# A change to a kernel

A Trainium2 kernel in Tile. Each change is traced through the code before it is run; then its result is given, and at the end why.

## The inputs

From the reference program:

~~~python
D_MODEL = 1024
BATCH = 1
SEQ = 512
DEPTH = 2
DEC_BATCH = 8
DEC_SEQ = 8
PAST_LEN = 4096
PAGE_SIZE = 128
GLA_H = 4
GLA_DK = 32
GLA_DV = 64
GLA_WIDTH = GLA_H * GLA_DV
GLA_GATE_RANK = 16
GLA_GATE_TEMP = 16.0
GLA_CHUNK = 16
RET_H = 4
RET_DK = 64
RET_DV = 64
RET_WIDTH = RET_H * RET_DV
RET_CHUNK = 64
ROPE_BASE = 10000.0
SSD_H = 8
SSD_P = 64
SSD_WIDTH = SSD_H * SSD_P
SSD_G = 2
SSD_N = 64
SSD_CONV_W = 4
SSD_CONV_DIM = SSD_WIDTH + 2 * SSD_G * SSD_N
SSD_CHUNK = 64
D_MIX = GLA_WIDTH + RET_WIDTH + SSD_WIDTH
MOE_GROUPS = 4
MOE_PER_GROUP = 4
MOE_EXPERTS = MOE_GROUPS * MOE_PER_GROUP
MOE_TOPK = 2
MOE_FF = 256
ALPHA = (2 * DEPTH) ** 0.25
BETA = (8 * DEPTH) ** -0.25
EPS = 1e-5
IN_WIDTHS = (GLA_H * GLA_DK, GLA_H * GLA_DK, GLA_WIDTH, GLA_GATE_RANK, GLA_WIDTH,
             RET_H * RET_DK, RET_H * RET_DK, RET_WIDTH, RET_WIDTH,
             SSD_WIDTH, SSD_CONV_DIM, SSD_H)
N_IN = sum(IN_WIDTHS)
kernel_name = 'hymba_gla_ret_ssd_hmoe_step'
~~~

The reference program's inputs, by name, type and shape:

~~~text
x_prompt: float32 [1, 512, 1024]
x_sample: float32 [8, 8, 1024]
c_prompt: float32 [1, 1024]
c_sample: float32 [8, 1024]
state_gla: float32 [2, 8, 4, 32, 64]
state_ret: float32 [2, 8, 4, 64, 64]
state_ssd: float32 [2, 8, 8, 64, 64]
state_conv: float32 [2, 8, 3, 768]
w_ada: float32 [2, 1024, 6144]
b_ada: float32 [2, 6144]
w_in: float32 [2, 1024, 3096]
gla_w_gate: float32 [2, 16, 128]
gla_b_gate: float32 [2, 128]
gla_norm: float32 [2, 256]
ret_norm: float32 [2, 256]
ssd_conv_w: float32 [2, 4, 768]
ssd_conv_b: float32 [2, 768]
ssd_dt_bias: float32 [2, 8]
ssd_a_log: float32 [2, 8]
ssd_d: float32 [2, 8]
ssd_norm: float32 [2, 512]
w_out: float32 [2, 1024, 1024]
ln1_g: float32 [2, 1024]
ln1_b: float32 [2, 1024]
moe_w_group: float32 [2, 1024, 4]
moe_b_group: float32 [2, 4]
moe_w_expert: float32 [2, 1024, 16]
moe_b_expert: float32 [2, 16]
moe_w1: float32 [2, 16, 1024, 256]
moe_w3: float32 [2, 16, 1024, 256]
moe_w2: float32 [2, 16, 256, 1024]
ln2_g: float32 [2, 1024]
ln2_b: float32 [2, 1024]
~~~

## The kernel

This version passes the check below. Parts that the changes do not touch are left out, as marked.

~~~python
import math
from contextlib import ExitStack, nullcontext
import numpy as np
import concourse.bass as bass
import concourse.tile as tile
from concourse import mybir
F32 = mybir.dt.float32
F32R = mybir.dt.float32r
BF16 = mybir.dt.bfloat16
I32 = mybir.dt.int32
AF = mybir.ActivationFunctionType
ALU = mybir.AluOpType
AX = mybir.AxisListType
PSUM = bass.MemoryType.PSUM
DRAM = bass.MemoryType.DRAM
L = 2
D = 1024
KD = 8
# ... lines 19 to 23 left out
ALPHA = (2 * L) ** 0.25
EPS = 1e-5
NE = 16
NX = 4
NBLK = 3 * NE + NX
# ... lines 29 to 39 stand in the diff
LEAD, LEADS = 2, ((2, 1, 1, 1, 1), (2, 1, 1, 1, 1))
EARLY, CORDER = (0, 1), (0, 1, 4, 2, 3)
RORDER = (0, 4, 1, 2, 3)
MODS_SSD = (((0, 1), (0, 2),), ())
MODS_GLA = (((1, 0), (1, 1),), ())
# ... lines 45 to 49 left out
def _tables():
# ... lines 51 to 53 left out
    def put(name, a):
        a = np.asarray(a, np.float32)
        full = np.zeros((128,) + a.shape[1:], np.float32)
        full[: a.shape[0]] = a
        cols[name] = full.reshape(128, -1)
    same8 = (j // 8) == (i // 8)
    put("ident", np.eye(128))
    put("U", j <= i)
    put("SL", j > i)
    put("ones", np.ones((128, 128)))
    lev = []
    for half in (64, 32, 16, 8):
        blk = i // (2 * half) * (2 * half)
        ref = blk + half - 1
        right = i > ref
        lev.append(np.where(right, (j > ref) & (j <= i), (j > i) & (j <= ref)))
    put("LEV", np.stack(lev, 1))
    ref = i // 8 * 8 + 3
    put("BASE", np.where(i > ref, ((j > ref) & (j <= i)).astype(np.float32), -((j > i) & (j <= ref)).astype(np.float32)))
    put("Us", ((j <= i) & same8)[:64, :64])
    put("SLs", ((j > i) & same8)[:64, :64])
    put("m16", np.tile(((p[:, None] % 32) < 16), (1, 16)))
    i8 = np.array([8, 9, 10, 11, 12, 13, 14, 15, 24, 25, 26, 27, 28, 29, 30, 31])[None, :]
    jj = (p % 32)[:, None]
    put("m8", (jj // 16 == i8 // 16) & (jj % 16 < 8))
    i32 = np.arange(32)[None, :]
    put("mB", (jj // 8 == i32 // 8) & (jj <= i32))
    put("hm", (p[:, None] // 32) == np.arange(4)[None, :])
    put("bmask", ((p[:, None] // 8) == np.arange(8)[None, :])[:64])
# ... lines 83 to 89 left out
    put("g128", g128)
    put("g8", g8)
    put("iota4", np.tile(4.0 - np.arange(4), (128, 1)))
    put("iota16", np.tile(16.0 - np.arange(16), (128, 1)))
    rows = np.stack([np.tile((p - 127)[:, None, None], (1, 5, 2)),
                     np.tile((128 * np.arange(5)[:, None] + PL * np.arange(2) + 127 - NONE)[None], (128, 1, 1))], 3)
    put("tok", rows)
    put("off", 2 * NONE + (p[:, None] >= 64))
    put("iota384", np.tile(np.arange(384.0), (128, 1)))
    e, a = np.arange(80) % 16, np.arange(80) >= 32
    b = np.arange(16)
    put("keys", np.tile(15.0 - b + 65536.0 * np.maximum(2 - b, 0), (80, 1)))
    put("own", e[:, None] == b[None, :])
    put("ranks", np.where(a[:, None] == np.arange(32)[None, :] // 16, np.tile(np.array(RANK), 2)[None, :], -1))
# ... lines 104 to 109 stand in the diff
        offs[k] = (n, v.shape[1])
        n += v.shape[1]
    const = np.concatenate(list(cols.values()), 1)
    half = 32
    inv = (10000.0 ** (-np.arange(half) / half)).astype(np.float32)
# ... lines 115 to 130 left out
_CONST, _OFFS, _ROPE = _tables()
def build(nc, tc, a, dbg=None):
    with ExitStack() as ctx:
        _body(nc, tc, a, ctx, dbg)
def _body(nc, tc, a, ctx, dbg):
    pe, dve, act, pool, sp = nc.tensor, nc.vector, nc.scalar, nc.gpsimd, nc.sync
    def mkpool(stack, name, bufs=1, **kw):
        if kw.get("space") is None:
            kw["reuse_waits"] = "tile"
        return stack.enter_context(tc.tile_pool(name=name, bufs=bufs, **kw))
    cpool = mkpool(ctx, "const")
    psp = mkpool(ctx, "ps", 5, space=PSUM)
    psx = mkpool(ctx, "psx", 2, space=PSUM)
# ... lines 144 to 151 left out
        def tile(self, shape, dtype, name, tag=None, bufs=1):
            n, tag = math.prod(shape[1:]), tag or name
            if tag not in self.tags:
                self.tags[tag] = [self.used, n, bufs, 0]
                self.used += n * bufs
            o, m, bufs, i = self.tags[tag]
            assert n <= m and self.used <= self.t.shape[1]
            self.tags[tag][3] += 1
            v = self.t[:shape[0], o + m * (i % bufs):o + m * (i % bufs) + n]
            d = "abcd"[:len(shape) - 1]
            return v.rearrange(f"p ({' '.join(d)}) -> p {' '.join(d)}", **{c: k for c, k in zip(d[1:], shape[2:])}) if len(d) > 1 else v
    turns, held = [0], []
    def ps(cols=512, pl=None):
        if pl is None:
            turns[0] += 1
            pl = psx if turns[0] % 7 > 4 and not held else psp
# ... lines 168 to 171 left out
    nres = _OFFS["iota384"][0]
    cst = cpool.tile([128, -(-nres // 16) * 16], F32, name="cst")
    sp.dma_start(cst[:, 0:128], a["consts"][:, 0:128])
# ... lines 175 to 186 left out
    with ExitStack() as st:
        cp = mkpool(st, "cond")
# ... lines 189 to 201 left out
    def ada_steps(l, g):
        c0, turn = ((0, 0), (2048, 2), (4096, 0))[g]
        acc = pap.tile([128, 512], F32, name="ada", tag="ada")
        brow = lp.tile([128, 512], F32, name="brow", tag="brow", bufs=1)
        for q in range(4):
            o = c0 + 512 * ((q + turn) % 4)
            src = a["b_ada"][l:l + 1, o:o + 512]
            sp.dma_start(brow[32 * q:32 * q + 32], bass.AP(tensor=src.tensor, offset=src.offset, ap=[[0, 32], [1, 512]]))
        for k in range(KD):
            w = wraw.tile([128, 2048], F32, name="wada", tag="raw")
            sp.dma_start(w, a["w_ada"][l, 128 * k:128 * (k + 1), c0:c0 + 2048])
            for q in range(4):
                o = 512 * ((q + turn) % 4)
# ... lines 215 to 262 left out
        sp.dma_start(dst, bass.AP(tensor=src.tensor, offset=src.offset, ap=[[0, 128], [1, src.shape[-1]]]))
# ... lines 264 to 285 left out
        dve.tensor_scalar(yi, v.bitcast(I32), 1, None, op0=ALU.logical_shift_right)
# ... lines 287 to 297 left out
        dve.tensor_scalar(yi, v.bitcast(I32), 1, None, op0=ALU.logical_shift_right)
# ... lines 299 to 323 left out
    def tok_chunk(hT, w, t, evac):
        vh, vl = [x.rearrange("p (k n) -> p k n", k=KD) for x in w]
        n, xs = tp_(t), tsl(t)
# ... lines 327 to 525 left out
    def ssd(l, sp_, mp, norms, cv, bz, rows, dt, las, gates):
# ... lines 527 to 557 left out
        for t in ORDER:
# ... lines 559 to 658 left out
            for h in range(2):
                act.activation(y[:n, 4 * h:4 * h + 4, :],
                               gates[2 + h][:n, t, :].rearrange("p (h d) -> p h d", h=4), AF.Square,
                               accum_out=jk[:n, h:h + 1])
# ... lines 663 to 688 left out
    def gla(l, gp, q, k, v, la, lac, gates):
# ... lines 690 to 713 left out
        for t in range(4):
# ... lines 715 to 745 left out
            X = PT[t % 2]
# ... lines 747 to 832 left out
        X = gp.tile([64, 4, 64], F32, name="Xs")
# ... lines 834 to 878 left out
    def ret(l, rp, qk, v, gates):
        def norm(t, n, o):
            ov = o[:n].rearrange("p (h d) -> p h d", h=4)
            st = rp.tile([128, 4, 6], F32, name="rst", tag="rst", bufs=2)
# ... lines 883 to 895 left out
        for i, t in enumerate(ORDER):
# ... lines 897 to 925 left out
            X = rp.tile([128, 4, 128], F32, name="X", tag="X", bufs=2)
# ... lines 927 to 973 left out
            for hp in range(2):
                pu = ps()
                for h2 in range(2):
                    h = 2 * hp + h2
                    vx = rp.tile([64, 8, 64], F32, name="vx", tag="qm", bufs=1)
# ... lines 979 to 986 left out
        for h2 in range(2):
            rr = slice(64 * h2, 64 * h2 + 64)
            sp.dma_start(a["ret_p"][l, rr], S[rr, :, 64 * h2:64 * h2 + 64])
    def choose(t, lg, tp, R):
# ... lines 991 to 997 left out
        def first_max(tmp, x, m, iota):
            dve.scalar_tensor_tensor(tmp, x, m, iota[:n], op0=ALU.is_ge, op1=ALU.mult)
# ... lines 1000 to 1013 left out
    def weigh(t, tp, R, gl, gm, m1, m2):
# ... lines 1015 to 1019 left out
        act.activation(g4, gl, AF.Exp, bias=gm, accum_out=z)
# ... lines 1021 to 1026 left out
    def hot(t, R, S, c):
        n = tp_(t)
        for i in range(2):
            dve.tensor_scalar(S[i][:n, c], R["iota"][:n, c], R["rk"][:n, t, i:i + 1], None, op0=ALU.is_equal)
    def rank(t, tp, R, S, c=slice(0, 384)):
# ... lines 1032 to 1044 left out
        for i in range(2):
            dve.scalar_tensor_tensor(jk[:, i], p, -1.0, R["oh"][:n, t, i], op0=ALU.add, op1=ALU.mult, accum_out=rk[:n, t, i:i + 1])
# ... lines 1047 to 1052 left out
    def turns_of(tp, R):
        keys, own, ranks = [R["iota"][0:80, _OFFS[c][0] - nres:sum(_OFFS[c]) - nres] for c in ("keys", "own", "ranks")]
# ... lines 1055 to 1059 left out
        dve.scalar_tensor_tensor(j, key, 1.0, own, op0=ALU.mult, op1=ALU.mult, accum_out=col[:, 0:1])
        dve.scalar_tensor_tensor(j, key, col[:, 0:1], ones[0:80, 0:16], op0=ALU.is_gt, op1=ALU.mult, accum_out=col[:, 1:2])
        dve.tensor_scalar(perm, ranks, col[:, 1:2], None, op0=ALU.is_equal)
        dve.scalar_tensor_tensor(j, p, 1.0, own, op0=ALU.mult, op1=ALU.mult, accum_out=col[:, 2:3])
        return perm, col[:, 2:3]
    def counts(tp, R, tabs, perm, count):
        q = ps(256)[0:1, 0:32]
        o = _OFFS["expert"][0] - nres
        pe.matmul(q[:, 0:16], count[0:16], perm[0:16, 0:16], start=True, stop=True)
        pe.matmul(q[:, 16:32], R["iota"][0:16, o:o + 1], perm[0:16, 0:16], start=True, stop=True)
        dve.tensor_copy(tabs[2][:, NX + 3:NX + 19], q[:, 16:32])
        p = q[:, 0:16]
        b, j = tp.tile([1, 5], F32, name="bits"), tp.tile([1, 4, 16], F32, name="bitj")
        for i in range(2):
            dve.scalar_tensor_tensor(j[:, i], p, 128.0 * (i + 1), R["iota"][0:1, 465:481], op0=ALU.is_gt, op1=ALU.mult, accum_out=b[:, i + 1:i + 2])
# ... lines 1075 to 1084 stand in the diff
            for i in range(2):
                pe.matmul(p[:, 32 * j:32 * (j + 1)], S[i][:k, 128 * j:128 * (j + 1)], A[:k, i].rearrange("p a e -> p (a e)"),
                          start=(first and i + j == 0), stop=(last and i == 1), skip_group_check=True)
    def left_over(R, raw, tabs):
        used = [0]
# ... lines 1090 to 1094 left out
        iota = tl(256)
        sp.dma_start(iota, a["consts"][:, nres + 128:nres + 384])
        p = psx.tile([128, 64], F32, name="ps", tag="ps")
# ... lines 1098 to 1101 left out
        for t in ORDER:
            n = tp_(t)
            for i in range(2):
                dve.tensor_scalar(r[:n, t, i:i + 1], R["rk"][:n, t, i:i + 1], -256.0, None, op0=ALU.add)
                dve.tensor_scalar(S[i][:n], iota[:n], r[:n, t, i:i + 1], None, op0=ALU.is_equal)
            numbers(R, t, A[:n])
            place(A, S, t, p, t == ORDER[0], t == ORDER[-1])
        pc = psx.tile([128, 64], F32, name="ps", tag="ps")[:, 0:16]
# ... lines 1110 to 1114 left out
        for b in range(2):
            dve.tensor_scalar(has[:, b], pc, 384.0 + 128 * b, None, op0=ALU.is_gt)
# ... lines 1117 to 1126 left out
        sel, jk, ds, es = tl(2, 16), tl(2, 16), tl(NX), tl(NX)[0:1]
        for j in range(NX):
            dve.scalar_tensor_tensor(sel, num, j + 1.0, has, op0=ALU.is_equal, op1=ALU.mult)
            dve.scalar_tensor_tensor(jk, pv[:, :, 0], 1.0, sel, op0=ALU.mult, op1=ALU.mult, accum_out=ds[:, j:j + 1])
            dve.scalar_tensor_tensor(jk, pv[:, :, 1], 1.0, sel, op0=ALU.mult, op1=ALU.mult, accum_out=tabs[1][:, 3 * NE + j:3 * NE + j + 1])
            dve.scalar_tensor_tensor(jk[0:1], sel[0:1], 1.0, bc(C("iota16")[0:1], 1, 2), op0=ALU.mult, op1=ALU.mult, accum_out=es[:, j:j + 1])
        c = slice(3 * NE, 3 * NE + NX)
        dve.tensor_scalar(tabs[0][:, c], ds, float(NONE), None, op0=ALU.add)
        dve.tensor_scalar(es, es, -1.0, 16.0, op0=ALU.mult, op1=ALU.add)
        dve.tensor_scalar(tabs[2][:, 0:NX], es, NE - 1.0, None, op0=ALU.min)
    def expert_piece(l, e, i, w):
        nm = ("moe_w1", "moe_w3", "moe_w2")[i]
        src = a[nm][l, e] if isinstance(e, int) else a[nm][l, bass.ds(e, 1)].rearrange("o a b -> (o a) b")
        nk = 2 if i == 2 else KD
        sp.dma_start(w.rearrange("p (k n) -> p k n", k=nk), src.rearrange("(p k) n -> p k n", p=128))
    def expert_w(l, e, out):
        for i, w in enumerate(out):
            expert_piece(l, e, i, w)
        return list(out)
    class Ahead:
        def __init__(self, l):
            self.l, self.raw, self.z = l, [], []
        def load(self, i, w=None):
            c = C_SZ + 256 * i
            self.raw.append(load_w(a["w_in"][self.l, :, c:c + 256], 256, w))
        def split(self):
            self.z.append(split(self.raw.pop(0)))
    class Block:
        def __init__(self, col, tabs, scat, X, x, hid, ys, sl, pl, rows=128, plain=False):
            self.rows, self.to = rows, tabs[0][:rows, col:col + 1]
            self.col, self.tabs, self.scat, self.pl, self.plain = col, tabs, scat, pl, plain
            self.X, self.hT, self.ys, (self.sl, self.slp) = X, hid, ys, sl
            if plain:
# ... lines 1160 to 1162 left out
        def gather(self, r=None):
            r = r or slice(0, self.rows)
            self.got = pool.indirect_dma_start(out=self.X[r], out_offset=None, in_=hbuf[:, :],
                                    in_offset=bass.IndirectOffsetOnAxis(ap=self.tabs[0][r, self.col:self.col + 1], axis=0),
                                    bounds_check=NY - 1, oob_is_err=False)
        def split(self, i):
            self.w[i] = split(self.w[i])
        def turn(self):
            for h in range(2):
                p = ps(pl=self.pl)
                for k in range(4):
                    c = 512 * h + 128 * k
                    pe.transpose(p[:, 128 * k:128 * (k + 1)], self.X[:, c:c + 128], ident)
                pv = p.rearrange("p (k n) -> p k n", k=4)
                r = slice(4 * h, 4 * h + 4)
                if self.plain:
                    act.activation(self.xT[:, r], pv, AF.Copy)
                    continue
                act.activation(self.xh[:, r], pv, AF.Copy)
                dve.tensor_tensor(self.xl[:, r], pv, self.xh[:, r].bitcast(F32), op=ALU.subtract)
        def up(self, i):
            p = ps(256, self.pl)
            if self.plain:
                v = self.w[i].rearrange("p (k n) -> p k n", k=KD)
                for k in range(KD):
                    pe.matmul(p, self.xT[:, k], v[:, k], start=(k == 0), stop=(k == KD - 1))
            else:
                vh, vl = [w.rearrange("p (k n) -> p k n", k=KD) for w in self.w[i]]
                for x, v in ((self.xh, vh), (self.xh, vl), (self.xl, vh)):
                    for k in range(KD):
                        pe.matmul(p, x[:, k], v[:, k], start=(x is self.xh and v is vh and k == 0), stop=(x is self.xl and k == KD - 1))
            if i == 0:
                act.activation(self.sl, p, AF.Silu)
            else:
                dve.tensor_tensor(self.slp.rearrange("p f a -> p a f"), self.sl.rearrange("p (a f) -> p a f", f=2),
                                  p.rearrange("p (a f) -> p a f", f=2), op=ALU.mult)
        def hid(self):
            p = ps(256, self.pl)
            for f in range(2):
                pe.transpose(p[:, 128 * f:128 * (f + 1)], self.slp[:, f], ident)
            act.activation(self.hT, p.rearrange("p (f n) -> p f n", f=2), AF.Copy)
        def down(self):
            b, ys, wt = self.col, self.ys, self.tabs[1]
            v = self.w[2].rearrange("p (f n) -> p f n", f=2)
            for h in range(2):
                c = slice(512 * h, 512 * (h + 1))
                p = ps(pl=self.pl)
                for f in range(2):
                    pe.matmul(p, self.hT[:, f], v[:, f, c], start=(f == 0), stop=(f == 1))
                if h == 0:
                    act.activation(ys[:, c], p, AF.Copy, scale=wt[:, b:b + 1])
                else:
                    dve.tensor_scalar(ys[:, c], p, wt[:, b:b + 1], None, op0=ALU.mult)
        def scatter(self, r=None):
            r = r or slice(0, self.rows)
            return self.put(ybuf[:, :], self.ys[r], self.to[r], NY)
        def put(self, out, rows, to, n):
            st = pool.indirect_dma_start(out=out, in_=rows, in_offset=None,
                                         out_offset=bass.IndirectOffsetOnAxis(ap=to, axis=0),
                                         bounds_check=n - 1, oob_is_err=False)
            for o in self.scat:
                tc.declare_no_dep(st.ins, o.ins, reason="every choice of every token has its own row")
            self.scat.append(st)
            return st
    class Light(Block):
        def __init__(self, col, tabs, scat, X, x, hid, ys, sl, pl, part=0):
            super().__init__(col, tabs, scat, X, x, hid, ys, sl, pl, plain=True)
            self.part = part
            self.xT = x.rearrange("p k n -> p (k n)")[:, 512 * part:512 * part + 512].rearrange("p (k n) -> p k n", k=KD)
        def gather(self, r=None):
            if not self.part:
                return super().gather(slice(0, 64))
            pool.indirect_dma_start(out=self.X[:, 0:512], out_offset=None, in_=hbuf[:, :].rearrange("t (h c) -> (t h) c", h=2),
                                    in_offset=bass.IndirectOffsetOnAxis(ap=self.tabs[3][:, 1, self.col:self.col + 1], axis=0),
                                    bounds_check=2 * NY - 1, oob_is_err=False)
        def turn(self):
            p = ps(pl=self.pl)
            if self.part:
                for k in range(4):
                    pe.transpose(p[:, 128 * k:128 * (k + 1)], self.X[:, 128 * k:128 * (k + 1)], ident)
                act.activation(self.xT.rearrange("p (h k) n -> p k h n", h=2), p.rearrange("p (k h n) -> p k h n", k=4, h=2), AF.Copy)
                return
# ... lines 1245 to 1251 stand in the diff
                for i in range(2):
                    pe.matmul(p[64 * i:64 * i + 64], self.xT[:, k], v[i][:, k], start=(k == 0), stop=(k == KD - 1))
            sl, slp = self.sl[0:64], self.slp[0:64]
            act.activation(sl, p[0:64], AF.Silu)
            dve.tensor_tensor(slp.rearrange("p f a -> p a f"), sl.rearrange("p (a f) -> p a f", f=2),
                              p[64:128].rearrange("p (a f) -> p a f", f=2), op=ALU.mult)
        def hid(self):
            p = ps(256, self.pl)
            for f in range(2):
                pe.transpose(p[:, 64 * f:64 * (f + 1)], self.slp[0:64, f], ident[0:64, 0:64])
            act.activation(self.hT[:, :, 0:64], p[:, 0:128].rearrange("p (f n) -> p f n", f=2), AF.Copy)
        def down(self):
            v = self.w[2].rearrange("p (f n) -> p f n", f=2)
            p = ps(pl=self.pl)
            for f in range(2):
                for h in range(2):
                    pe.matmul(p[64 * h:64 * h + 64], self.hT[:, f, 0:64], v[:, f, 512 * h:512 * (h + 1)], start=(f == 0), stop=(f == 1))
            act.activation(self.ys[:, 0:512], p, AF.Copy, scale=self.tabs[4][:, self.part, self.col:self.col + 1])
        def scatter(self, r=None):
            return self.put(ybuf[:, :].rearrange("t (h c) -> (t h) c", h=2), self.ys[:, 0:512],
                            self.tabs[3][:, self.part, self.col:self.col + 1], 2 * NY)
# ... lines 1273 to 1287 left out
    def phase_a(l, S, hT, gates, sL, z):
        norms = []
        mods = [chain(*[ada_steps(*g) for g in w[l]]) for w in (MODS_SSD, MODS_GLA)]
        with ExitStack() as st:
            mp = mkpool(st, "mix", side="right")
            la, lac, dt, las, rows = decays(l, S, hT, mp, z)
            gq = mkpool(st, "gq", side="right")
            (q, k, v), steps = gla_in(S, hT, gq)
            with ExitStack() as st2:
# ... lines 1297 to 1304 left out
            with ExitStack() as st2:
# ... lines 1306 to 1314 left out
    def phase_b(l, gates, nrm, gst, slots, rqk, rv, x, R, tabs, rst, fill):
        if l == 0:
            sp.dma_start(x[0:64, 4, :], a["xs"])
            sp.dma_start(x[:, 0:4, :], a["xp"].rearrange("(t p) d -> p t d", p=128))
# ... lines 1319 to 1322 left out
        rp = mkpool(rst, "rows1")
        g1 = rp.tile([128, 2, D], F32, name="g1")
        load_mod_rows(g1, l, 0, 0)
        load_mod_rows(g1, l, 0, 1)
        wr = rp.tile([128, KD, 20], F32, name="wr")
        sp.dma_start(wr, a["wr"][l, 0])
        br = rp.tile([128, 20], F32, name="br")
        load_row(br, a["br"][l:l + 1, :])
        tp = mkpool(rst, "tB")
        R["O"], R["Os"] = rp.tile([128, NT, 16], BF16, name="O"), rp.tile([128, 16], BF16, name="Os")
        An = rp.tile([128, NT, 2, 5, 16], BF16, name="A")
# ... lines 1334 to 1341 stand in the diff
        mp = mkpool(gst, "mT", side="right")
        rtp = Views(slots)
        def load_out(j):
            w = wraw.tile([128, 2048], F32, name="wraw", tag="raw")
# ... lines 1346 to 1348 left out
        def out_turn(t, js):
            n = tp_(t)
            p = ps()
            for i, j in enumerate(js):
# ... lines 1353 to 1360 left out
        def out_part(t, turned, ws, first, mid=None):
# ... lines 1362 to 1372 left out
            for j in js[:-1]:
                for h in range(2):
                    part(pp[h], slice(512 * h, 512 * (h + 1)), j)
            for h in range(2):
                c = slice(512 * h, 512 * (h + 1))
# ... lines 1378 to 1383 left out
                else:
                    dve.scalar_tensor_tensor(x[:n, t, c], m[:n], 1.0, x[:n, t, c], op0=ALU.mult, op1=ALU.add, accum_out=sums[:n, t, h:h + 1])
# ... lines 1386 to 1389 left out
        sums = rp.tile([128, NT, 2], F32, name="sums")
        def load_rows(r):
            for i in (2, 3):
                w = rp.tile([128, D], F32, name=f"r{i}", tag=f"r{i}", bufs=1)
# ... lines 1394 to 1398 left out
        def stat(t):
# ... lines 1400 to 1405 left out
            if t != ORDER[-1]:
                dve.tensor_scalar(mu, sums[:n, t, 0:1], sums[:n, t, 1:2], -1.0 / D, op0=ALU.add, op1=ALU.mult)
                act.activation(hps[t][:n].rearrange("p k n -> p (k n)"), x[:n, t], AF.Square, bias=mu, accum_out=var)
                rsqrt1(rstd, var, tp, 1.0 / D)
            else:
                st = tp.tile([128, 2, 6], F32, name="bnst")
                mv = tp.tile([128, 2], F32, name="bnmv")
                for h in range(2):
                    dve.bn_stats(st[:n, h, :], x[:n, t, 512 * h:512 * (h + 1)])
                dve.bn_aggr(mv[:n], st[:n].rearrange("p a b -> p (a b)"))
# ... lines 1416 to 1436 left out
        def turn(t):
            n = tp_(t)
            hT = turns_[t] = tp.tile([128, KD, 128], F32, name="h2T", tag="h2T", bufs=1)
            for h in range(2):
                p = ps()
                for k in range(4):
                    c = 4 * h + k
                    src = x[:, t, 128 * c:128 * (c + 1)] if t < 4 else hps[t][:n, c]
                    pe.transpose(p[:, 128 * k:128 * k + n], src, ident[:n, :n])
                act.activation(hT[:, 4 * h:4 * h + 4, :n], p.rearrange("p (k n) -> p k n", k=4)[:, :, :n], AF.Copy)
# ... lines 1447 to 1470 left out
            wr_ = tp.tile([128, 2], F32, name="wr", tag="wr", bufs=2)[:n]
# ... lines 1472 to 1491 left out
        def rest():
# ... lines 1493 to 1498 left out
            with tc.issue_after(exp.ins):
                last.append(act.activation(tp.tile([128, 2], F32, name="jsilu"), ones[:, 0:2], AF.Silu))
        def finish(tq):
# ... lines 1502 to 1508 left out
            srci, wslot = [tabs[i][:, 0:3 * NE].rearrange("p (j e) -> p j e", j=3) for i in range(2)]
            dve.tensor_scalar(srci[:, 0, 2:], pv[:, 0, 0, 2:], float(NONE), None, op0=ALU.add)
            dve.tensor_scalar(srci[:, 1:3], pv[:, 1:3, 0], float(NONE), None, op0=ALU.add)
            act.activation(wslot, pv[:, :, 1], AF.Copy)
# ... lines 1513 to 1517 left out
            dve.tensor_scalar(tabs[3], pv[:, :, 0], 2.0, C("off"), op0=ALU.mult, op1=ALU.add)
            act.activation(tabs[4], pv[:, :, 1], AF.Copy)
# ... lines 1520 to 1534 left out
        for i, t in enumerate(ORDER):
# ... lines 1536 to 1539 left out
            if not i:
                with tc.issue_after(o.ins), tc.issue_after(cur[2].ins):
# ... lines 1542 to 1554 left out
        pt = psx.tile([128, 400], F32, name="ps", tag="ps")
        held.append(pt)
        turned = out_turn(ORDER[0], (0, 1))
        for i, t in enumerate(ORDER):
# ... lines 1559 to 1561 left out
            out_part(t, turned, ws, False, (lambda: turn((0, 1, 2)[i - 2])) if i > 1 else None)
# ... lines 1563 to 1565 left out
            if i == 2:
                chosen(0)
                turn(4)
# ... lines 1569 to 1577 left out
        turn(t)
# ... lines 1579 to 1583 left out
        dve.scalar_tensor_tensor(tabs[0][:, 0:2], pt[:, 384:386], float(NONE), tabs0, op0=ALU.add, op1=ALU.add)
        perm, count = turns_of(tp, R)
        counts(tp, R, tabs, perm, count)
        rest()
        return last, finish
    def experts(last, finish, l, x, R, tabs, slots, rqk, rv, ahead):
# ... lines 1590 to 1594 left out
        scat = []
        with ExitStack() as sE:
            third_ = mkpool(sE, "w3rd", side="right")
            ep = mkpool(sE, "ep", side="right")
            ep.tile([128, 8], F32, name="odd")
            Xm, Xx = Xs, [ep.tile([128, D], F32, name=f"X{i}") for i in range(2)]
            for X in (*Xm, Xx[1]):
                pool.memset(X, 0.0)
            xs = [ep.tile([128, KD, 128], F32R, name=f"x{c}") for c in "hl"]
            xf = ep.tile([128, KD, 128], F32, name="xf")
            hids = [ep.tile([128, 2, 128], F32, name=f"hid{i}") for i in range(4)]
            sl2 = rv.rearrange("p t d -> p (t d)")[:, D:D + 256], lp.tile([128, 2, 128], F32, name="slp2", tag="gtanh", bufs=2)
            yss = [ep.tile([128, D], F32, name=f"ys{i}") for i in range(4)]
            w3rd = third_.tile([128, 3 * 2048], F32, name="w3rd")
            w3rd = [w3rd[:, 2048 * i:2048 * (i + 1)] for i in range(3)]
            def room(b):
                return [wraw.tile([128, 2048], F32, name="wraw", tag="raw") for _ in range(3)] if b % 3 == 0 else (slots[:3], w3rd)[b % 3 - 1][:]
            def aside(b):
                if 2 <= b < 2 + NT:
# ... lines 1614 to 1620 stand in the diff
                    for i in range(2):
                        ahead.load(i, w3rd[i])
                if b == NE - 2:
                    o = _OFFS["iota256"][0]
                    src = lp.tile([128, 4, 2], F32, name="srcf", tag="ab", bufs=1)
                    to = src[:, 2].bitcast(I32)
                    sp.dma_start(hot[:, 0:256], a["consts"][:, o:o + 256])
                    dve.tensor_copy(src[:, 0], tabs[0][:, NE - 2:NE])
                    dve.tensor_scalar(src[:, 1], src[:, 0], float(PL), -float(PL), op0=ALU.is_ge, op1=ALU.mult)
                    dve.tensor_tensor(src[:, 1], src[:, 1], src[:, 0], op=ALU.add)
                    dve.tensor_scalar(src[:, 3], src[:, 1], 256.0, float(NONE), op0=ALU.is_lt, op1=ALU.mult)
                    dve.tensor_tensor(to, src[:, 0], src[:, 3], op=ALU.add)
                    for i in (1, 0):
                        bl[NE - 2 + i].to = to[:ROWS[NE - 2 + i], i:i + 1]
# ... lines 1635 to 1642 left out
            def light(b, X, pl, part, y):
                return Light(b, tabs, scat, X, xf, hids[b % 2 if part == 0 else 2], y, sl if part == 0 else sl2, pl, part)
            kept = [Xm[(NE - 1) % 3 + 1], Xm[(NE - 1) % 3]]
            bl = [light(b, Xm[b % 3], psp, 0, yss[b % 3]) if b in LIGHT else
                  Block(b, tabs, scat, Xm[b % 3], xs, hids[b % 2], yss[b % 3] if b < NE - 2 else kept[b - NE + 2], sl, psp, ROWS[b]) for b in range(NE)]
            hot = rv.rearrange("p t d -> p (t d)")
            loads = {}
            ys = {t: slots[i].rearrange("p (k n) -> p k n", k=2) for i, t in enumerate(CORDER[2:])}
            def take(t):
                n = tp_(t)
# ... lines 1653 to 1668 stand in the diff
                    ids[b] = sp.value_load(tabs[2][0:1, NX + 3 + b:NX + 4 + b], min_val=0, max_val=NE - 1)
                if i == 0:
                    bl[b].w = room(b)
                expert_piece(l, ids[b], i, bl[b].w[i])
            for b in range(2):
                for i in range(3):
                    load(b, i)
            bl[0].gather()
# ... lines 1677 to 1699 stand in the diff
                q.scatter()
            steps = finish(Xx[0])
            next(steps)
            bl[0].turn()
# ... lines 1704 to 1730 stand in the diff
                load_row(ln1[:, i], a["ln"][l, i:i + 1, :])
                act.activation(ln1[:, i], ln1[:, i], AF.Copy, scale=ALPHA)
            for b in range(NE + 1):
                if 0 < b < NE:
                    if b in LIGHT:
                        bl[b].up()
                    else:
                        bl[b].up(0)
                if b + 1 < NE and b + 1 not in LIGHT:
                    raw = bl[b + 1].w
                    bl[b + 1].w = list(raw)
# ... lines 1742 to 1803 stand in the diff
                            for i in range(2):
                                load(b + 4, i)
                if b > 0:
                    bl[b - 1].down()
# ... lines 1808 to 1814 stand in the diff
                                tc.declare_no_dep(st.ins, o.ins, reason="other rows")
                if b == 0:
                    load(2, 2)
                elif b + 2 < NE:
                    load(b + 2, 2)
                if b < NE:
                    bl[b].hid()
# ... lines 1822 to 1828 left out
    def combine(x, tail, rv, sG, leads):
        rp = mkpool(sG, "comb")
# ... lines 1831 to 1833 left out
        def pre(t):
            n = tp_(t)
            sums[t] = []
            for h in range(2):
                c, p = slice(512 * h, 512 * (h + 1)), ps()
# ... lines 1839 to 1841 left out
                for i, (m, r) in enumerate(rows):
                    pe.matmul(p[:n], m, r[:, c], start=(i == 0), stop=(i == len(rows) - 1))
                sums[t].append(p)
        def total(t):
            n = tp_(t)
            xt, y = x[:n, t], ys[t][:n, 0]
            st = rp.tile([128, 6], F32, name="cst", tag="cst", bufs=4)[:n]
            mu, var = st[:, 2:3], st[:, 3:4]
            bn = ys[t][:n, 1, 0:12].rearrange("p (h a) -> p h a", h=2)
            for h in range(2):
                c = slice(512 * h, 512 * (h + 1))
# ... lines 1853 to 1856 left out
            if t == EARLY[0]:
                dve.bn_aggr(st[:, 2:4], ys[t][:n, 1, 0:12])
                return st
            dve.scalar_tensor_tensor(xt, y, 1.0, xt, op0=ALU.mult, op1=ALU.add, accum_out=st[:, 0:1])
            dve.tensor_scalar(mu, st[:, 0:1], -1.0 / D, None, op0=ALU.mult)
            act.activation(y, xt, AF.Square, bias=mu, accum_out=var)
            return st
# ... lines 1864 to 1874 left out
        for t in CORDER:
            mu, var, rstd, b = [sts[t][:, j:j + 1] for j in range(2, 6)]
            if t == EARLY[0]:
                rsqrt1(rstd, var, rp)
                o = dve.tensor_scalar(b, mu, rstd, -1.0, op0=ALU.mult, op1=ALU.mult)
            else:
                rsqrt1(rstd, var, rp, 1.0 / D)
# ... lines 1882 to 1897 left out
    def enter(l, gst, hst, ahead):
# ... lines 1899 to 1909 left out
        def tile_in(t, xt, AB, tp, mid=None):
# ... lines 1911 to 1913 left out
            late.append(t)
# ... lines 1915 to 1922 left out
    gst, hst = ExitStack(), ExitStack()
    ada_group(0, 0)
    with ExitStack() as sX:
        xp = mkpool(sX, "xA")
        x = xp.tile([128, NT, D], F32, name="x")
        ahead = Ahead(0)
        sp.dma_start(x[0:64, 4, :], a["xs"])
        ahead.load(0)
        sp.dma_start(x[:, 0, :], a["xp"][tsl(0)])
        ahead.load(1)
        for t in range(1, 4):
            sp.dma_start(x[:, t, :], a["xp"][tsl(t)])
        sp.dma_start(cst[:, 128:nres], a["consts"][:, 128:nres])
        gates, nrm, hT, S, tile_in, tile_z = enter(0, gst, hst, ahead)
        AB = feat_ab(0, xp)
        ahead.split()
        with tc.issue_after(split.hi.ins):
            tile_in(4, x[:64, 4], AB, xp)
        for t in ORDER[1:]:
            tile_in(t, x[:, t], AB, xp, None if t else ahead.split)
    for l in range(L):
        with ExitStack() as sL:
            rqk, rv = phase_a(l, S, hT, gates, sL, tile_z)
            hst.close()
            xp = mkpool(sL, "xB")
            x = xp.tile([128, NT, D], F32, name="x")
            rt = lp.tile([128, 256], F32, name="route", tag="gtanh", bufs=2)
            R = dict(oh=rt[:, 0:160].rearrange("p (t i e) -> p t i e", t=NT, i=2), w=rt[:, 160:170].rearrange("p (t i) -> p t i", t=NT),
                     rk=rt[:, 170:180].rearrange("p (t i) -> p t i", t=NT))
# ... lines 1952 to 1958 stand in the diff
                fill = chain(*[ada_steps(*g) for g in MODS_B[l]])
                last, finish = phase_b(l, gates, nrm, gst, slots, rqk, rv, x, R, tabs, rst, fill)
                gst.close()
            for _ in fill:
                pass
            ahead = Ahead(l + 1) if l + 1 < L else None
            tail = experts(last, finish, l, x, R, tabs, slots, rqk, rv, ahead)
# ... lines 1966 to 1970 left out
            with ExitStack() as sG:
                tiles = combine(x, tail, rv, sG, LEADS[l])
                next(tiles)
                if l + 1 < L:
                    gst, hst = ExitStack(), ExitStack()
# ... lines 1976 to 1984 left out
                    with tc.issue_after(load.ins):
# ... lines 1986 to 1991 left out
                else:
# ... lines 1993 to 1995 left out
                    for t, mu, rstd, b, o, load in tiles:
# ... lines 1997 to 2003 left out
                        for h in range(2):
                            c = slice(512 * h, 512 * (h + 1)) if t == 3 else slice(0, D)
# ... lines 2006 to 2011 left out
_H = [("xp", (NP, D)), ("xs", (NS, D)), ("cT", (128, KD, 9)), ("consts", _CONST.shape), ("rope", _ROPE.shape),
# ... lines 2013 to 2015 left out
      ("w_out", (L, D, D)), ("ln", (L, 4, D)), ("lnT", (L, 128, 2, KD)), ("wr", (L, 2, 128, KD, 20)), ("br", (L, 20)),
# ... lines 2017 to 2020 left out
def _lay(i):
# ... lines 2022 to 2024 left out
    o["xp"] = i["x_prompt"].reshape(NP, D)
    o["xs"] = i["x_sample"].reshape(NS, D)
    o["cT"] = c([i["c_prompt"], i["c_sample"]], 0).T.reshape(KD, 128, 9).transpose(1, 0, 2)
    o["consts"] = _CONST
# ... lines 2029 to 2039 left out
    wr = c([i["moe_w_group"], i["moe_w_expert"]], 2)
    o["wr"] = np.stack([wr.reshape(L, 128, KD, 20), wr.reshape(L, KD, 128, 20).transpose(0, 2, 1, 3)], 1)
# ... lines 2042 to 2045 left out
def _unlay(r):
    gp = r["gla_p"].reshape(L, 1, 4, 32, 64)
    rp = r["ret_p"].reshape(L, 2, 64, 2, 64).transpose(0, 3, 1, 2, 4).reshape(L, 1, 4, 64, 64)
    sp = r["ssd_p"].reshape(L, 2, 64, 4, 64).transpose(0, 1, 3, 2, 4).reshape(L, 1, 8, 64, 64)
# ... lines 2050 to 2054 left out
    out = (r["yp"].reshape(1, NP, D), r["ys"].reshape(NB, 8, D), gp, rp, sp, cp, gs, rs, ss, cs)
    return tuple(np.ascontiguousarray(x) for x in out)
# ... lines 2057 to 2071 left out
~~~

## The check

Each version is built for the chip and then run in the instruction-level simulator with its race detector on. The run must end, and the outputs must be finite and agree with the reference within bounds. A version can fail by a data race, a semaphore race, a deadlock, NaN or inf, wrong values, a read of memory that it has not written, or a refusal by the build. The simulator fills memory that was never written with NaN and refuses most reads of bytes that still belong to an earlier tile. Tile gives a tile its slot at its first write; tiles of one tag take their slots in the order in which the code first writes them, while other ready work may be reordered; a deadlock over slots is found when the kernel is built.

## Change 1, to the kernel above

~~~diff
--- before.py
+++ after.py
@@ -29,11 +29,10 @@
 RANK = (0, 1, 2, 13, 12, 3, 11, 10, 4, 9, 8, 7, 6, 5, 14, 15)
 LIGHT = [b for b in range(NE - 2) if RANK[b] < 2 or RANK[b] > 8]
 ROWS = [min(128, 2 * T // max(r - 1, 1)) for r in RANK]
-HALF = [64 if r > 80 else r for r in ROWS]
-GSPLIT, SSPLIT = (9,), tuple(range(NE - 2))
 SECOND = [b for b in range(NE) if RANK[b] < 2 + 2 * T // 129]
-SOON = (2,)
 THIRD = [b for b in range(NE) if RANK[b] < 2 + 2 * T // 257]
+MORE = [b for b in SECOND if b not in LIGHT]
+LIGHTS, NXS, THIRDS = sum(1 << b for b in LIGHT), 16, {b: 19 + i for i, b in enumerate(b for b in THIRD if b not in LIGHT)}
 PL, NONE = T, 2047
 NY = PL + T
 ORDER = (4, 0, 1, 2, 3)
@@ -104,6 +103,7 @@
     put("expert", e[:, None])
     put("beyond", np.tile(np.array([64.0 if b in LIGHT else 128.0 for b in range(NE)]), (128, 1)))
     put("pow2", np.tile(2.0 ** np.arange(16), (128, 1)))
+    put("pow3", np.tile([2.0 ** THIRDS[b] if b in THIRDS else 0.0 for b in range(NE)], (128, 1)))
     put("iota256", np.tile(np.arange(256.0), (128, 1)))
     offs, n = {}, 0
     for k, v in cols.items():
@@ -1075,10 +1075,11 @@
         dve.tensor_scalar(j[:, 2], p, 384.0, None, op0=ALU.is_gt)
         dve.scalar_tensor_tensor(j[:, 2], p, 512.0, j[:, 2], op0=ALU.is_gt, op1=ALU.add, accum_out=b[:, 0:1])
         dve.tensor_copy(tabs[2][:, NX:NX + 3], b[:, 0:3])
-        dve.scalar_tensor_tensor(j[:, 3], p, float(min(HALF[:NE - 2])), R["iota"][0:1, 465:481], op0=ALU.is_gt, op1=ALU.mult, accum_out=b[:, 3:4])
         dve.tensor_tensor(j[:, 0], p, R["iota"][0:1, 449:465], op=ALU.is_gt)
-        dve.scalar_tensor_tensor(j[:, 0], j[:, 0], 1.0, R["iota"][0:1, 465:481], op0=ALU.mult, op1=ALU.mult, accum_out=b[:, 4:5])
-        dve.tensor_copy(tabs[2][:, NX + 19:NX + 21], b[:, 3:5])
+        dve.scalar_tensor_tensor(j[:, 0], j[:, 0], 1.0, R["iota"][0:1, 465:481], op0=ALU.mult, op1=ALU.mult, accum_out=b[:, 3:4])
+        dve.scalar_tensor_tensor(j[:, 3], p, 256.0, R["iota"][0:1, 481:497], op0=ALU.is_gt, op1=ALU.mult, accum_out=b[:, 4:5])
+        dve.scalar_tensor_tensor(b[:, 3:4], b[:, 0:1], 2.0 ** NXS, b[:, 3:4], op0=ALU.mult, op1=ALU.add)
+        dve.tensor_tensor(tabs[2][:, NX + 19:NX + 20], b[:, 3:4], b[:, 4:5], op=ALU.add)
     def place(A, S, t, p, first, last):
         k = tp_(t)
         for j in range(2):
@@ -1245,7 +1246,7 @@
             for k in range(KD):
                 pe.transpose(p[:, 64 * k:64 * (k + 1)], self.X[0:64, 128 * k:128 * (k + 1)], ident[0:64, 0:64])
             act.activation(self.xT, p.rearrange("p (k n) -> p k n", k=KD), AF.Copy)
-        def up(self):
+        def up(self, i=0):
             v = [w.rearrange("p (k n) -> p k n", k=KD) for w in self.w[:2]]
             p = ps(256, self.pl)
             for k in range(KD):
@@ -1334,8 +1335,8 @@
         R["ur"] = rp.tile([128, 2, 128], BF16, name="ur")
         pool.tensor_copy(R["ur"][:, 0], U)
         pool.tensor_copy(R["ur"][:, 1], ones)
-        R["iota"] = rp.tile([128, 481], F32, name="iota")
-        sp.dma_start(R["iota"], a["consts"][:, nres:nres + 481])
+        R["iota"] = rp.tile([128, 497], F32, name="iota")
+        sp.dma_start(R["iota"], a["consts"][:, nres:nres + 497])
         wm = rp.tile([128, KD, 2, 20], F32, name="wm")
         sp.dma_start(wm[:, :, 0], a["wr"][l, 1])
         wsum = rp.tile([128, 2, 20], F32, name="wsum")
@@ -1614,7 +1615,7 @@
                     n, xt = tp_(b - 2), x[:tp_(b - 2), b - 2]
                     st = R["stat"][:n, b - 2]
                     act.activation(xt, xt, AF.Identity, scale=st[:, 1:2], bias=st[:, 2:3])
-                    with tc.issue_after(bl[max(k for k in range(min(b + 3, NE)) if k not in GSPLIT)].got.ins):
+                    with tc.issue_after(bl[min(b + 2, NE - 1)].got.ins):
                         pool.tensor_tensor(xt, xt, ln1[:n, 0], op=ALU.mult)
                         pool.tensor_tensor(xt, xt, ln1[:n, 1], op=ALU.add)
                 if b == NE - 2 and ahead:
@@ -1653,16 +1654,14 @@
                 if t not in ys:
                     ys[t] = wraw.tile([128, 2048], F32, name="wraw", tag="raw").rearrange("p (k n) -> p k n", k=2)
                 loads[t] = [sp.dma_start(ys[t][:n, k], ybuf[PL * k + 128 * t:PL * k + 128 * t + n]) for k in range(2)]
-            bx = {b: light(b, Xx[b % 2], psx, 1, yss[3]) for b in LIGHT}
-            b2 = {b: Block(NE + b, tabs, scat, Xx[b % 2], xf if b in LIGHT else xs, hids[2], yss[3], sl2, psx, plain=b in LIGHT) for b in SECOND}
-            b3 = {b: Block(2 * NE + b, tabs, scat, Xx[(b + (b in SOON)) % 2], xf if b in LIGHT else xs, hids[3], yss[(b + 2) % 3], sl2, psx, plain=b in LIGHT)
-                  for b in THIRD}
-            def two(b):
-                return tc.If((beyond & (1 << b)) > 0)
-            def three(b, f):
-                if b in THIRD:
-                    with tc.If((third & (1 << b)) > 0):
-                        f()
+            bx = {b: light(b, Xx[0], psx, 1, yss[3]) for b in LIGHT}
+            b2, b3, k = {}, {}, 0
+            for b in SECOND:
+                for i, d in enumerate((b2, b3)):
+                    if i == 0 or b in THIRD:
+                        d[b] = Block((1 + i) * NE + b, tabs, scat, Xx[k % 2], xf if b in LIGHT else xs, hids[2 + i], yss[3] if i == 0 else yss[(b + 1) % 3],
+                                     sl2, psx, plain=b in LIGHT)
+                        k += 1
             ids = {0: 0, 1: 1}
             def load(b, i):
                 if b not in ids:
@@ -1677,23 +1676,21 @@
             bl[1].gather()
             for i in range(2):
                 pool.memset(ln1[:, i, 0:1], 0.0)
-            nx, second, third, beyond = [nc.values_load(tabs[2][0:1, i:i + 1], min_val=0, max_val=m)
-                                         for i, m in ((NX, NX), (NX + 1, 2 ** NE - 1), (NX + 2, 2 ** NE - 1), (NX + 20, 2 ** NE - 1))]
-            half = pool.value_load(tabs[2][0:1, NX + 19:NX + 20], min_val=0, max_val=2 ** NE - 1)
-            def parts(b, f, both):
-                h, r = HALF[b], ROWS[b]
-                if b not in LIGHT and h < r and both:
-                    with tc.If((half & (1 << b)) > 0) as big:
-                        o = [f(slice(0, r))]
-                    with big.Else():
-                        o.append(f(slice(0, h)))
-                    return o
-                return [f(slice(0, r))]
+            flags = nc.values_load(tabs[2][0:1, NX + 19:NX + 20], min_val=0, max_val=2 ** 23)
+            def bit(i):
+                return tc.If((flags & (1 << i)) > 0)
+            def extra(q, w):
+                q.w = w
+                q.turn()
+                for i in range(2):
+                    q.up(i)
+                q.hid()
+                q.down()
             def whole(q, w):
                 q.w = w
                 q.gather()
                 q.turn()
-                for i in range(2):
+                for i in range(1 if isinstance(q, Light) else 2):
                     q.up(i)
                 q.hid()
                 q.down()
@@ -1704,27 +1701,44 @@
             next(steps)
             bl[2].gather()
             pool.memset(Xx[0], 0.0)
+            dve.memset(yss[3], 0.0)
+            dve.memset(yss[0][:, 512:], 0.0)
             with tc.issue_after(last[0].ins), tc.issue_after(last[1].ins):
                 bl[0].up()
-            wr = w3rd[0]
-            with tc.If(nx > 0), ExitStack() as sI:
-                for j in range(NX):
-                    if j == 0:
-                        left_over(R, wr, tabs)
-                    else:
-                        sI.enter_context(tc.If(nx > j))
-                    q = Block(3 * NE + j, tabs, scat, Xx[0], xf, hids[2 + j % 2], yss[j % 2], sl2, psx, plain=True)
-                    e = sp.value_load(tabs[2][0:1, j:j + 1], min_val=0, max_val=NE - 1)
-                    q.w = [wr] * 3
-                    q.gather()
-                    q.turn()
-                    for i in range(2):
-                        expert_piece(l, e, i, wr)
-                        q.up(i)
-                    expert_piece(l, e, 2, wr)
-                    q.hid()
-                    q.down()
-                    q.scatter()
+            with tc.If((flags & (LIGHTS | 7 << NXS)) > 0):
+                for b in LIGHT:
+                    with bit(b):
+                        e = sp.value_load(tabs[2][0:1, NX + 3 + b:NX + 4 + b], min_val=0, max_val=NE - 1)
+                        for i in range(3):
+                            expert_piece(l, e, i, w3rd[i])
+                        whole(bx[b], w3rd)
+                        if b in SECOND:
+                            second, third = [nc.values_load(tabs[2][0:1, i:i + 1], min_val=0, max_val=2 ** NE - 1) for i in (NX + 1, NX + 2)]
+                            with tc.If((second & (1 << b)) > 0):
+                                whole(b2[b], w3rd)
+                            if b in THIRD:
+                                with tc.If((third & (1 << b)) > 0):
+                                    whole(b3[b], w3rd)
+                nx = nc.values_load(tabs[2][0:1, NX:NX + 1], min_val=0, max_val=NX)
+                wr = w3rd[0]
+                with tc.If(nx > 0), ExitStack() as sI:
+                    for j in range(NX):
+                        if j == 0:
+                            left_over(R, wr, tabs)
+                        else:
+                            sI.enter_context(tc.If(nx > j))
+                        q = Block(3 * NE + j, tabs, scat, Xx[0], xf, hids[2 + j % 2], yss[j % 2], sl2, psx, plain=True)
+                        e = sp.value_load(tabs[2][0:1, j:j + 1], min_val=0, max_val=NE - 1)
+                        q.w = [wr] * 3
+                        q.gather()
+                        q.turn()
+                        for i in range(2):
+                            expert_piece(l, e, i, wr)
+                            q.up(i)
+                        expert_piece(l, e, 2, wr)
+                        q.hid()
+                        q.down()
+                        q.scatter()
             for i in range(2):
                 load(2, i)
             for i in range(2):
@@ -1742,62 +1756,22 @@
                     bl[b + 1].split(0)
                 if b < NE and b not in LIGHT:
                     bl[b].up(1)
-                if b + 3 in GSPLIT:
-                    parts(b + 3, bl[b + 3].gather, True)
-                at_hand = [e for e in (b - 1, b, b + 1) if e in SECOND and e not in LIGHT or e == b and b in LIGHT]
-                if b in SECOND and b not in LIGHT:
-                    b2[b].w = bl[b].w
-                if b in THIRD and b not in LIGHT:
-                    b3[b].w = bl[b].w
-                with tc.If((beyond & sum(1 << e for e in at_hand)) > 0) if at_hand else nullcontext():
-                    if b - 1 in at_hand:
-                        with two(b - 1):
-                            b2[b - 1].down()
-                            b2[b - 1].scatter()
-                            def more():
-                                b3[b - 1].down()
-                                b3[b - 1].scatter()
-                            three(b - 1, more)
-                    if b in at_hand and b in LIGHT:
-                        with two(b):
-                            q = bx[b]
-                            q.w = bl[b].w
-                            q.gather()
-                            q.turn()
-                            q.up()
-                            q.hid()
-                            q.down()
-                            q.scatter()
-                            if b in SECOND:
-                                with tc.If((second & (1 << b)) > 0):
-                                    whole(b2[b], bl[b].w)
-                                    three(b, lambda: whole(b3[b], bl[b].w))
-                    elif b in at_hand:
-                        with two(b):
-                            b2[b].turn()
-                            if b not in SOON:
-                                three(b, lambda: b3[b].gather())
-                            b2[b].up(0)
-                            b2[b].up(1)
-                            b2[b].hid()
-                            def more():
-                                b3[b].turn()
-                                b3[b].up(0)
-                                b3[b].up(1)
-                                b3[b].hid()
-                            three(b, more)
-                    if b + 1 in at_hand:
-                        with two(b + 1):
-                            b2[b + 1].gather()
-                            if b + 1 in SOON:
-                                three(b + 1, lambda: b3[b + 1].gather())
+                if b in MORE:
+                    with bit(b):
+                        extra(b2[b], bl[b].w)
+                        if b in THIRD:
+                            with bit(THIRDS[b]):
+                                extra(b3[b], bl[b].w)
                 if b < NE and b in LIGHT and b + 3 < NE:
                     for i in range(2):
                         load(b + 3, i)
                 if b + 1 < NE:
                     bl[b + 1].turn()
-                    if b + 3 < NE and b + 3 not in GSPLIT:
+                    if b + 3 < NE:
                         bl[b + 3].gather()
+                    for e, d in ((b + 1, b3), (b + 2, b2)):
+                        if e in MORE and e in d:
+                            d[e].gather()
                     if b + 1 not in LIGHT:
                         bl[b + 1].split(1)
                         if b + 4 < NE:
@@ -1808,7 +1782,10 @@
                     if b == NE - 1:
                         for t in EARLY:
                             take(t)
-                    st = parts(b - 1, bl[b - 1].scatter, b - 1 in SSPLIT)[0]
+                    st = bl[b - 1].scatter()
+                    for d in (b2, b3):
+                        if b in MORE and b in d:
+                            d[b].scatter()
                     if b >= NE - 1:
                         for t in EARLY:
                             for o in loads[t]:
@@ -1952,7 +1929,7 @@
             R["stat"] = xp.tile([128, NT, 4], F32, name="stat")
             R["perm"] = xp.tile([80, 32], F32, name="perm")
             tabs = [xp.tile([128, NBLK], I32, name="srci"),
-                    xp.tile([128, NBLK], F32, name="wslot"), xp.tile([1, NX + 21], I32, name="ebi"),
+                    xp.tile([128, NBLK], F32, name="wslot"), xp.tile([1, NX + 20], I32, name="ebi"),
                     rt[:, 180:212].bitcast(I32).rearrange("p (j e) -> p j e", j=2), rt[:, 212:244].rearrange("p (j e) -> p j e", j=2)]
             slots = mkpool(sL, "slots").tile([128, 8192], F32, name="slots")
             with ExitStack() as rst:
~~~

### Trace

1. The hunks, in order.
- Constants: `HALF`, `GSPLIT`, `SSPLIT` and `SOON` go; `MORE`, `LIGHTS`, `NXS` and `THIRDS` come.
- `_tables`: 16 columns `pow3` go in before `iota256`.
- `counts`: one packed flag word in `tabs[2][:, NX+19]`.
- `Light.up` gains an unused `i`.
- `R["iota"]` grows from 481 to 497 columns.
- `aside`: the `issue_after` target becomes `bl[min(b+2, NE-1)]`.
- `bx`, `b2`, `b3`: new `Xx` and `yss` assignments.
- One `flags` load; new `bit` and `extra`; `parts` goes.
- Two DVE memsets; overflow of light blocks moves ahead of the loop and uses `w3rd`.
- Loop: `extra` under `bit`; `b2` and `b3` gathers become unconditional.
- `b2` and `b3` scatters become unconditional.
- `ebi` shrinks to `NX+20`.

2. Sets. The definition of `T` is left out; the inputs hold 512 + 64 = 576 tokens, so `NY` = 1152.
- `LIGHT` = 0,1,3,4,6,7,9.
- 1152//129 = 8, so `SECOND` (rank < 10) = 0,1,2,5,8,9,10,11,12,13.
- 1152//257 = 4, so `THIRD` (rank < 6) = 0,1,2,5,8,13.
- `MORE` = 2,5,8,10,11,12,13 and `THIRDS` = {2:19, 5:20, 8:21, 13:22}.

3. Do the offsets agree? Columns after `nres` are iota384 0:384, keys 384:400, own 400:416, ranks 416:448, expert 448, beyond 449:465, pow2 465:481 and pow3 481:497. The slice `481:497` is `pow3`, and the 497-column DMA covers it. `iota256` is read through `_OFFS`, so its shift is followed. The tile grows by 64 bytes a partition.

4. Is the flag word exact?
- `b[:, 3:4]` sums 2^b where the count exceeds `beyond`: bits 0 to 15.
- `b[:, 0:1]` times 2^16 adds `nx`, bounded by `NX` = 4: bits 16 to 18.
- `b[:, 4:5]` gives bits 19 to 22 where the count exceeds 256, the threshold of the old `third`.
- The sum stays under 2^23. The Trainium skill, "VectorE: DVE Perf Modes", gives fp32 compute, exact for integers below 2^24, so the I32 write is exact.
- Each instruction has at most one PSUM input, `p`, and all operands start at partition 0.
- Column 23 is the last of the 24 in `ebi`, and the read of `NX+20` is gone.
- `LIGHTS | 7 << NXS` shifts first, and so masks the light bits and bits 16 to 18.

5. The early light section. `e` comes from `tabs[2][0:1, NX+3+b]`, whereas the main blocks 0 and 1 use `ids = {0: 0, 1: 1}`. Do they name the same expert? `keys` adds `65536.0 * np.maximum(2 - b, 0)`, which pins expert 0 to rank 0 and expert 1 to rank 1. `RANK` begins 0, 1, so they match.
`w3rd` is next filled by `load(2, i)`, since `room(2)` selects it, and that stands after the `If`. `xf` is overwritten only after `bl[0].up()`, and `bl[1].turn()` comes in trip 0. The extras use `sl2` and `hids[2]`/`hids[3]`, so the pending `slp` of block 0 survives. `whole` calls `Light.up(0)` once, which the new default argument accepts. `second` and `third` move out from under each other: a count over 256 also exceeds 128 and 64, so the same blocks run. The yield points of `finish`, which writes `tabs[3]` and `tabs[4]`, are left out; both printed `next(steps)` calls precede this section.

6. The `Xx` rotation. With `k` counted from 0: b2[2]=Xx0, b3[2]=Xx1, and likewise for 5 and 8. b2[9] takes k=10. Then b2[10]=Xx1, b2[11]=Xx0, b2[12]=Xx1, b2[13]=Xx0 and b3[13]=Xx1. Trip b gathers `b3[b+1]` and `b2[b+2]` after its own `extra`.
- Trip 0: b2[2] into Xx0. Trip 1: b3[2] into Xx1. Trip 2 turns both.
- Trips 3, 4, 5 and trips 6, 7, 8 repeat this.
- Trip 8, after b3[8] has turned Xx1: b2[10] into Xx1.
- Trip 9: b2[11] into Xx0, free since trip 8.
- Trip 10 uses Xx1 and refills it for b2[12]. Trip 11 uses Xx0 and refills it for b2[13].
- Trip 12 uses Xx1 and refills it for b3[13]. Trip 13 uses both.
Every refill follows the last read of the previous content in program order. Both tiles are cleared by `pool.memset`, so skipped rows are finite.

7. Unconditional scatters: are their sources written when the `If` is skipped?
- `b2` reads all of `yss[3]`, covered by `dve.memset(yss[3], 0.0)`.
- `b3` reads `yss[(b+1) % 3]`, which is `yss[0]` for 2, 5, 8 and `yss[2]` for 13.
- At trip 2, `yss[0]` columns 0:512 were written on all 128 partitions by the light `bl[0].down()` in trip 1. Columns 512 onward are covered by `dve.memset(yss[0][:, 512:], 0.0)`.
- `yss[2]` was fully written by `bl[2].down()` in trip 3.
Both reads land on written bytes.

8. Do those scatters clobber anything? `b3[b].down` writes `yss[(b+1)%3]`, last used by `bl[b-2]`, which was scattered in trip b-1 and is next written by `bl[b+1].down` in trip b+2. `bl[b-1].down` in trip b uses `yss[(b-1)%3]`, a different tile. For `ybuf`, `srci[:, 1:3]` is the placed value plus `NONE` = 2047. An empty slot stays 2047, above `bounds_check` 1151 with `oob_is_err=False`, so a skipped block writes no row. `declare_no_dep` in `put` joins scatters only to scatters; the reads of `ys` stay tracked against the next `down`. `take(t)` at trip 15 is freed only from `st`, the scatter of `bl[b-1]`, so it still follows the scatters of trip 13.

9. Weights in `extra`. `down` now runs in trip b, not b+1, and needs `w[2]`. `load(2, 2)` is issued in trip 0 and `load(b + 2, 2)` in trip b, so block 13 has its piece from trip 11, two trips early. `w[0]` and `w[1]` were both split in trip b-1. `xs` is rewritten by `extra` between `bl[b].up(1)` and `bl[b+1].turn()`, where no block needs it. The body of `split` and its slot count are left out. The last use of the split tiles stays in trip b, after `bl[b+1].split(0)`, so no lifetime lengthens.

10. Removed blocks. Without `parts`, block 9 gathers after `bl[7].turn()` into `Xm[0]`, which block 6 turned in trip 5. Main scatters of the blocks outside `LIGHT` send all `ROWS[b]` rows, the spare ones dropped by the bounds check. `aside(b)` needs `bl[b+2].got`, set in trip b-1, and `Light.gather` with part 0 sets it through `super().gather`. The removed constructs held no explicit semaphore. The new memsets sit on DVE behind the `finish` steps and touch tiles that nothing reads before them. On registers, one load replaces five at the top level, while `second`, `third`, `e` and `nx` live only inside the early `If`. The Trainium skill does not say how many nested loads fit.

11. Weighing. No fault is certain. What remains possible is a build limit on registers or nesting, and the 64 added bytes against an SBUF total that cannot be formed from the printed lines. The riskiest new access is the unconditional scatter of `b3[2]` from `yss[0]` in trip 2, closed by `dve.memset(yss[0][:, 512:], 0.0)` together with `bl[0].down()`. The version should pass.

Verdict before the run: it passes the check (chance of passing: 80 in 100).

### Result

The version passed the check. It also gave the right result on a Trainium2 chip.

## Why change 1 passed

A near version read memory that it had not written, or went out of bounds:

~~~text
RuntimeError: Attempt to read data for sbuf tensor ys0_4648 (id: 483) accessed memory that's potentially conflicting with
  - hT1_191 (line 1880, 
~~~

From that version to this one:

~~~diff
--- before.py
+++ after.py
@@ -1702,4 +1702,6 @@
             bl[2].gather()
             pool.memset(Xx[0], 0.0)
+            dve.memset(yss[3], 0.0)
+            dve.memset(yss[0][:, 512:], 0.0)
             with tc.issue_after(last[0].ins), tc.issue_after(last[1].ins):
                 bl[0].up()
~~~

The change moves the `b2` and `b3` scatters of the `MORE` blocks out of their `If`, while their writer, `extra`, stays under `bit`. The deciding rule comes from the check and the message: the simulator refuses most reads of bytes that still belong to an earlier tile.

`b3[2]`, `b3[5]` and `b3[8]` scatter from `yss[(b + 1) % 3]`, which is `yss[0]`, over all columns. The main blocks on that tile are 0, 3, 6, 9 and 12. The first four are light and write only `self.ys[:, 0:512]`; block 12 writes the whole tile in trip 13. With the conditional blocks skipped, only `dve.memset(yss[0][:, 512:], 0.0)` writes columns 512 onward before trip 2.

The near version lacks that line, and its message names `ys0_4648` against `hT1_191`. The reader is not named; it is likely `b3[2].scatter()`. Before the change each extra scatter followed its own `down()` inside the same `If`.

`dve.memset(yss[3], 0.0)` covers the `b2` scatters in the same way. The message does not name that tile, likely because a conditional `down()` had filled it; removing this line alone is not run.

Empty slots likely hold `NONE` and fall to `bounds_check`, so the stale bytes might do no harm on a chip; the near version on a chip is not run.

The trace in hindsight. Step 7 decided it, and step 11 named the same read and memset that the near version exposes. One clause of step 8 is false: "next written by `bl[b+1].down` in trip b+2" holds for 2, 5 and 8, but for 13 `bl[14]` writes `kept[0]`, and no printed `down()` writes `yss[2]` again. The conclusion stands.

Step 2 inferred `T` = 576. Steps 5, 8, 9 and 10 rested on left-out lines: the yields of `finish`, the value of empty slots, `split`, and the call of `aside`. The pass settles the doubts on registers, `If` nesting and the 64 added bytes.

To carry over. When a scatter moves out of the `If` that holds its writer, list the unconditional writes to its source tile before its first trip, column range by column range, since an earlier user may have written only half of the tile.
